# A change to a kernel

A Trainium2 kernel in Tile for eight cores. Each change is traced through the code before it is run; then its result is given, and at the end why.

## The inputs

From the reference program:

~~~python
D_MODEL = 2048
BATCH = 1
SEQ = 256
DEPTH = 4
GRID_W = 64
CTX_LEN = 256
N_MIXERS = 3
EPS = 1e-6
F_GROUPS = 4
M_HEADS = 8
M_DQK = D_MODEL // (2 * M_HEADS)
M_DV = D_MODEL // M_HEADS
M_QK = M_HEADS * M_DQK
M_V = M_HEADS * M_DV
M_CHUNK = 64
M_IN = 2 * M_QK + 3 * M_V + 4 * M_HEADS
A_HEADS = 16
A_KV = 4
A_HD = 128
A_GROUP = A_HEADS // A_KV
A_Q = A_HEADS * A_HD
A_KVW = A_KV * A_HD
A_IN = 2 * A_Q + 2 * A_KVW
A_BLOCK = 128
A_ROT_AXIS = A_HD // 2
ROPE_THETA = 10000.0
N_FNET = (DEPTH + 2) // 3
N_MLSTM = (DEPTH + 1) // 3
N_ATTN = DEPTH // 3
kernel_name = 'hybrid_fnet_mlstm_gqa_prefix_dit'
_drawn_inputs = setup_float32
def setup_float32(seed: int = 0) -> dict:
    key = jax.random.key(0)
    ks = jax.random.split(key, 20)
    D = D_MODEL
    nrm = lambda k, shape, s: jax.random.normal(k, shape, jnp.float32) * s
    f_bias = jnp.linspace(3.0, 6.0, M_HEADS, dtype=jnp.float32)
    base = jnp.stack([jnp.zeros_like(f_bias), f_bias, jnp.zeros_like(f_bias), f_bias])
    b_gate = (base[None] + nrm(ks[11], (N_MLSTM, 4, M_HEADS), 0.1)).reshape(N_MLSTM, 4 * M_HEADS)
    return {
        'x': nrm(ks[0], (BATCH, SEQ, D), 1.0),
        'c': nrm(ks[1], (BATCH, D), 1.0),
        'ctx': nrm(ks[2], (BATCH, CTX_LEN, D), 1.0),
        'c_ctx': nrm(ks[3], (D,), 1.0),
        'ada_w': nrm(ks[4], (DEPTH, D, 3 * D), 0.5 * D ** -0.5),
        'ada_b': nrm(ks[5], (DEPTH, 3 * D), 0.01),
        'norm_g': 1.0 + nrm(ks[6], (DEPTH, D), 0.02),
        'fnet_w_gate': nrm(ks[7], (N_FNET, D, D), D ** -0.5),
        'fnet_w_out': nrm(ks[8], (N_FNET, D, D), D ** -0.5),
        'mlstm_w_in': nrm(ks[9], (N_MLSTM, D, M_IN), D ** -0.5),
        'mlstm_b_gate': b_gate,
        'mlstm_hn': 1.0 + nrm(ks[12], (N_MLSTM, M_V), 0.02),
        'mlstm_w_out': nrm(ks[13], (N_MLSTM, M_V, D), M_V ** -0.5),
        'attn_w_in': nrm(ks[14], (N_ATTN, D, A_IN), D ** -0.5),
        'attn_qn': 1.0 + nrm(ks[15], (N_ATTN, A_HD), 0.02),
        'attn_kn': 1.0 + nrm(ks[16], (N_ATTN, A_HD), 0.02),
        'attn_w_out': nrm(ks[17], (N_ATTN, A_Q, D), A_Q ** -0.5),
        'final_g': 1.0 + nrm(ks[18], (D,), 0.02),
    }
def setup_float32(seed=0):
    import zlib
    import numpy as np
    out = dict(_drawn_inputs(seed))
    spreads = {}
    factors = {'ada_b': 3.548,
     'norm_g': 4.366,
     'mlstm_hn': 8.0,
     'attn_qn': 8.0,
     'attn_kn': 8.0,
     'final_g': 2.84}
    for name, (base, spread) in spreads.items():
        noise = np.random.default_rng([zlib.crc32(name.encode()), seed]).standard_normal(out[name].shape)
        drawn = base * np.exp(spread * noise) if base else spread * noise
        out[name] = __import__('jax').numpy.asarray(drawn.astype(out[name].dtype))
    for name, factor in factors.items():
        out[name] = (out[name] * factor).astype(out[name].dtype)
    return out
def setup_inputs():
    return {k: jnp.asarray(v).astype(jnp.bfloat16) for k, v in setup_float32(0).items()}
~~~

## The kernel

This version passes the check below. Parts that the changes do not touch are left out, as marked.

~~~python
import numpy as np
import concourse.bass as bass
from concourse import mybir
F32 = mybir.dt.float32
F16 = mybir.dt.float16
BF16 = mybir.dt.bfloat16
AF = mybir.ActivationFunctionType
OP = mybir.AluOpType
AX = mybir.AxisListType
D = 2048
KT = 16
P = 128
T = 256
GROUPS = [list(range(8))]
EPS = 1e-6
MID_SCALE = 1.0 / 64.0
def input_shard_spec():
    cols = ("core_a", "core_b", "hbm")
    return {
        "x": (None, None, cols),
        "ctx": (None, None, cols),
        "norm_g": (None, cols),
        "fnet_w_gate": (None, None, cols),
        "fnet_w_out": (None, None, cols),
        "mlstm_hn": (None, cols),
        "mlstm_w_out": (None, None, cols),
        "attn_w_out": (None, None, cols),
    }
def _hi_lo(a):
    hi = a.astype(np.float16)
    lo = (a - hi.astype(np.float64)).astype(np.float16)
    return hi, lo
def _constants(nc):
    c = {}
    c["ident32"] = nc.inline_tensor(np.eye(P, dtype=np.float32), name="c_ident32")
# ... lines 36 to 39 left out
    for par in range(2):
        sl = slice(256 * par, 256 * par + 256)
        halves.append(np.concatenate([np.cos(ang)[:, sl], np.sin(ang)[:, sl]], axis=1))
    td = np.stack(halves)
    hi, lo = _hi_lo(td)
    c["td_hi"] = nc.inline_tensor(hi, name="c_td_hi")
    c["td_lo"] = nc.inline_tensor(lo, name="c_td_lo")
    t = np.arange(256)
    angt = 2 * np.pi * ((t[:, None] * t[None, :]) % 256) / 256
    tt = np.concatenate([np.cos(angt), -np.sin(angt)], axis=1)
    hi, lo = _hi_lo(tt)
    c["tt_hi"] = nc.inline_tensor(hi, name="c_tt_hi")
    c["tt_lo"] = nc.inline_tensor(lo, name="c_tt_lo")
# ... lines 53 to 62 left out
    c["cos"] = nc.inline_tensor(np.cos(ra).astype(np.float32), name="c_cos")
    c["sin"] = nc.inline_tensor(np.sin(ra).astype(np.float32), name="c_sin")
    c["onehot"] = nc.inline_tensor(np.eye(8, dtype=np.float32), name="c_onehot")
    return c
def kernel(tc, ins, outs):
    nc = tc.nc
    cst = _constants(nc)
    pid = nc.sync.partition_id()
# ... lines 71 to 85 left out
    ):
        def psA(shape=(P, 512), dt=F32):
            return pa.tile(list(shape), dt, name="psA", tag="A")
        def psB(shape=(P, 512), dt=F32):
            return pb.tile(list(shape), dt, name="psB", tag="B")
        def psC(shape=(P, 512), dt=F32):
            return pc.tile(list(shape), dt, name="psC", tag="C")
        def load(pool, shape, dt, src, name, eng=None, tag=None):
            t = pool.tile(list(shape), dt, name=name, **({"tag": tag} if tag else {}))
            (eng or nc.sync).dma_start(out=t[:], in_=src)
            return t
        mm = nc.tensor.matmul
        ident32 = load(cp, [P, P], F32, cst["ident32"][:, :], "ident32", nc.scalar)
        ident16 = load(cp, [P, P], F16, cst["ident16"][:, :], "ident16", nc.scalar)
        ccol = cp.tile([P, 2, KT], BF16, name="ccol")
        nc.scalar.dma_start(out=ccol[:, 0, :], in_=ins["c"][0].rearrange("(p k) -> p k", p=P))
        nc.scalar.dma_start(out=ccol[:, 1, :], in_=ins["c_ctx"].rearrange("(p k) -> p k", p=P))
        xin = {}
        for s, nm in (("C", "ctx"), ("L", "x")):
            xin[s] = load(kp, [P, 2, 256], BF16, ins[nm][0].rearrange("(b p) f -> p b f", p=P), "xin" + s, tag="xin" + s)
        prow = cp.tile([16, 256], BF16, name="prow")
# ... lines 107 to 113 left out
        def load_ada(i, j):
            t = ap_.tile([P, KT, 256], BF16, name=f"ada{i}{j}", tag="ada")
            nc.sync.dma_start(
                out=t[:],
                in_=ins["ada_w"][i].rearrange("(p k) c -> p k c", k=KT)[:, :, bass.ds(pid * 256 + j * D, 256)],
            )
            ada_chunks[i, j] = t
        def load_w(src, n, name, tag=None, eng=None):
            return load(wp, [P, KT, n], BF16, src, name, eng, tag)
        kview = lambda a: a.rearrange("(k p) c -> p k c", p=P)
        load_ada(0, 1)
        load_ada(0, 0)
        wg0 = load_w(kview(ins["fnet_w_gate"][0]), 256, "wg0", tag="wg")
        td_hi = load(cp, [P, 4, 512], F16, cst["td_hi"][bass.ds(pid % 2, 1), :, :].rearrange("o (k p) c -> p (o k) c", p=P), "td_hi")
        td_lo = load(cp, [P, 4, 512], F16, cst["td_lo"][bass.ds(pid % 2, 1), :, :].rearrange("o (k p) c -> p (o k) c", p=P), "td_lo", tag="td_lo")
        tt_hi = load(cp, [P, 2, 512], F16, cst["tt_hi"].rearrange("(k p) c -> p k c", p=P), "tt_hi")
        tt_lo = load(cp, [P, 2, 512], F16, cst["tt_lo"].rearrange("(k p) c -> p k c", p=P), "tt_lo")
        load_ada(0, 2)
        wo0 = load_w(kview(ins["fnet_w_out"][0]), 256, "wo0", tag="wo")
        ones32 = cp.tile([P, P], F32, name="ones32")
        nc.vector.memset(ones32[:], 1.0)
        mhalf = cp.tile([P, 8], F32, name="mhalf")
        nc.gpsimd.memset(mhalf[:], -0.5)
        ident16b = cp.tile([P, P], BF16, name="ident16b")
        nc.vector.tensor_copy(out=ident16b[:], in_=ident16[:])
        pcol = cp.tile([P, 2, 16], F32, name="pcol")
# ... lines 140 to 143 left out
        fgcol = cp.tile([P, 2], F32, name="fgcol")
# ... lines 145 to 148 left out
        sc = cp.tile([P, KT, 4], F16, name="sc")
        th = cp.tile([P, 2, KT], F32, name="cth")
        sc32 = cp.tile([P, 2, KT], F32, name="sc32")
# ... lines 152 to 157 left out
        SI = {"L": 0, "C": 1}
        adav = {}
        def ada(i, j):
            w = ada_chunks[i, j]
            ps = psC()
            for m in range(2):
                for k in range(KT):
                    mm(ps[:, m * 4:m * 4 + 4], w[:, k, m * 128:(m + 1) * 128], sc[:, k, :], start=(k == 0), stop=(k == KT - 1))
            v = cp.tile([P, 2, 2], F32, name=f"adav{i}{j}")
            lo = sp.tile([P, 2, 2], F32, name="adalo")
            pv = ps[:, 0:8].rearrange("p (m h s) -> p m h s", m=2, h=2)
            nc.vector.tensor_copy(out=lo[:], in_=pv[:, :, 1, :])
            nc.vector.tensor_tensor(out=v[:], in0=pv[:, :, 0, :], in1=lo[:], op=OP.add)
            for m in range(2):
                nc.vector.tensor_scalar(out=v[:, m, :], in0=v[:, m, :], scalar1=pcol[:, m, i * 3 + j:i * 3 + j + 1], scalar2=(1.0 if j == 1 else 0.0), op0=OP.add, op1=OP.add)
                if j == 1:
                    nc.vector.tensor_scalar(out=v[:, m, :], in0=v[:, m, :], scalar1=pcol[:, m, 12 + i:13 + i], scalar2=None, op0=OP.mult)
            adav[i, j] = v
        xT = {}
        for s in "CL":
            xT[s] = kp.tile([P, 2, T], F32, name="xT" + s)
# ... lines 179 to 182 left out
            nc.vector.tensor_copy(out=xT[s][:], in_=pt[:])
        def gather(pairs, stream):
            with tc.collective(replica_groups=GROUPS, shared_outs=[o[:] for o, _ in pairs], sems=len(pairs), stream=stream) as cc:
                incs = []
                for (o, a), sem in zip(pairs, cc.sems):
                    incs.append(cc.remote_dma_broadcast_einops(o[:], a[:], remote_sem=sem, repeat="R p f -> S p R f"))
                for (o, a), sem, n in zip(pairs, cc.sems, incs):
                    cc.wait_inc(sem, n, acquire=[o[:]])
        def row_rstd(s):
            sq = f2.tile([P, 2, T], F32, name="sq", tag="F")
            nc.scalar.activation(out=sq[:], in_=xT[s][:], func=AF.Square)
            ps = psC()
            for b in range(2):
                for m in range(2):
                    mm(ps[:, b:b + 1], sq[:, m, b * 128:(b + 1) * 128], ones32[:, 0:1], start=(m == 0), stop=(m == 1))
            st = sp.tile([P, 2], F32, name="st" + s)
            nc.vector.tensor_copy(out=st[:], in_=ps[:, 0:2])
            sts = sp.tile([P, 8, 2], F32, name="sts" + s)
            gather([(sts, st)], s)
            ms = sp.tile([P, 2], F32, name="ms" + s)
            nc.vector.tensor_reduce(out=ms[:], in_=sts[:].rearrange("p r b -> p b r"), axis=AX.X, op=OP.add)
            nc.vector.tensor_scalar(out=ms[:], in0=ms[:], scalar1=1.0 / D, scalar2=EPS, op0=OP.mult, op1=OP.add)
            rs = sp.tile([P, 2], F32, name="rs" + s)
            nc.gpsimd.tensor_tensor(out=rs[:], in0=ms[:], in1=mhalf[:, 0:2], op=OP.pow)
            dg = s1.tile([P, 2, P], F32, name="dg" + s)
            for b in range(2):
                nc.vector.tensor_scalar(out=dg[:, b, :], in0=ident32[:], scalar1=rs[:, b:b + 1], scalar2=None, op0=OP.mult)
            pr = psB()
            mm(pr[:, 0:256], ones32[:], dg[:].rearrange("p b t -> p (b t)"), start=True, stop=True)
            return pr
        def bcast2(ap, n):
            return ap.rearrange("p (o t) -> p o t", o=1).broadcast_to([P, n, 256])
        def make_h(i, s, lo):
            pr = row_rstd(s)
            t = f2.tile([P, 2, T], F32, name="ht", tag="F")
            nc.vector.tensor_tensor(out=t[:], in0=xT[s][:], in1=bcast2(pr[:, 0:256], 2), op=OP.mult)
            hi = s1.tile([P, 512], F16, name="hi" + s)
            si = SI[s]
            a, b = adav[i, 1], adav[i, 0]
            if not lo:
                for m in range(2):
                    nc.vector.tensor_scalar(out=hi[:, m * 256:(m + 1) * 256], in0=t[:, m, :], scalar1=a[:, m, si:si + 1], scalar2=b[:, m, si:si + 1], op0=OP.mult, op1=OP.add)
                H = evp.tile([P, 8, 512], F16, name="Hh" + s)
                gather([(H, hi)], s)
                return H, None
            for m in range(2):
                nc.vector.tensor_scalar(out=t[:, m, :], in0=t[:, m, :], scalar1=a[:, m, si:si + 1], scalar2=b[:, m, si:si + 1], op0=OP.mult, op1=OP.add)
            return split_gather(t, s, "H")
        def split_gather(t, s, nm):
            hi = s1.tile([P, 512], F16, name="hi" + s)
            lw = s1.tile([P, 512], F16, name="lw" + s)
            tf = t[:].rearrange("p m t -> p (m t)")
            nc.scalar.activation(out=hi[:], in_=tf, func=AF.Copy)
            nc.vector.tensor_tensor(out=lw[:], in0=tf, in1=hi[:], op=OP.subtract)
            H = evp.tile([P, 8, 512], F16, name=nm + "h" + s, tag="Hh" + s)
            L = evp.tile([P, 8, 512], F16, name=nm + "l" + s, tag="Hl" + s)
            gather([(H, hi), (L, lw)], s)
            return H, L
        def kslice(H, k, a=0, n=256):
            o = (k % 2) * 256 + a
            return H[:, k // 2, o:o + n]
        def proj_T(w, c0, H, L, ps_ap):
            parts = [H] if L is None else [H, L]
            n = len(parts) * KT
            q = 0
            for h in parts:
                for k in range(KT):
                    mm(ps_ap, w[:, k, c0:c0 + 128], kslice(h, k), start=(q == 0), stop=(q == n - 1))
                    q += 1
        def silu2(ps_ap, name):
            th = f2.tile([P, 512], F32, name="zth", tag="F")
            nc.scalar.activation(out=th[:], in_=ps_ap, func=AF.Tanh, scale=0.5)
            z = f2.tile([P, 512], F32, name=name, tag="F")
            nc.vector.scalar_tensor_tensor(out=z[:], in0=th[:], scalar=1.0, in1=ps_ap, op0=OP.add, op1=OP.mult)
            return z
        def residual(i, s, w, H, L, gscale):
            g = adav[i, 2]
            si = SI[s]
            gs = sp.tile([P, 2], F32, name="gs" + s)
            nc.vector.tensor_scalar(out=gs[:], in0=g[:, :, si], scalar1=gscale, scalar2=None, op0=OP.mult)
            ps = psA()
            for m in range(2):
                proj_T(w, m * 128, H, L, ps[:, m * 256:(m + 1) * 256])
            for m in range(2):
                nc.vector.scalar_tensor_tensor(out=xT[s][:, m, :], in0=ps[:, m * 256:(m + 1) * 256], scalar=gs[:, m:m + 1], in1=xT[s][:, m, :], op0=OP.mult, op1=OP.add)
        grp = (pid_v // 2) * 2
        RS512 = float(1.0 / np.sqrt(512.0))
        def fnet_mid(s, H, L, wg):
            both = L is not None
            hg = s1.tile([P, 2, 512], F16, name="hg", tag="hg")
            nc.vector.tensor_copy(out=hg[:], in_=H[:, bass.ds(grp, 2), :])
            srcs = [hg]
            if both:
                lg = s1.tile([P, 2, 512], F16, name="lg", tag="lg")
                nc.vector.tensor_copy(out=lg[:], in_=L[:, bass.ds(grp, 2), :])
            psz = psA()
            for m in range(2):
                proj_T(wg, m * 128, H, L, psz[:, m * 256:(m + 1) * 256])
            zz = silu2(psz[:], "zz" + s)
            passes = [(hg, td_hi)] + ([(lg, td_hi), (hg, td_lo)] if both else [])
            ph, pl = [], []
            for b in range(2):
                ps = psA()
                n = len(passes) * 4
                q = 0
                for hsrc, tab in passes:
                    for k in range(4):
                        mm(ps[:], kslice(hsrc, k, b * 128, 128), tab[:, k, :], start=(q == 0), stop=(q == n - 1))
                        q += 1
                h = sp.tile([P, 512], F16, name=f"ph{b}", tag=f"q{b}")
                nc.scalar.activation(out=h[:], in_=ps[:], func=AF.Copy, scale=RS512)
                ph.append(h)
                if both:
                    l = sp.tile([P, 512], F16, name=f"pl{b}", tag=f"q{2 + b}")
                    nc.vector.scalar_tensor_tensor(out=l[:], in0=ps[:], scalar=RS512, in1=h[:], op0=OP.mult, op1=OP.subtract)
                    pl.append(l)
            passes = [(ph, tt_hi)] + ([(pl, tt_hi), (ph, tt_lo)] if both else [])
            psy = psA()
            for m in range(2):
                n = len(passes) * 4
                q = 0
                for src, tab in passes:
                    for b in range(2):
                        for cs in range(2):
                            mm(psy[:, m * 256:(m + 1) * 256], src[b][:, cs * 256 + m * 128:cs * 256 + m * 128 + 128], tab[:, b, cs * 256:cs * 256 + 256], start=(q == 0), stop=(q == n - 1))
                            q += 1
            c0 = 0.5 / 16.0 * MID_SCALE
            if both:
                t = f2.tile([P, 2, T], F32, name="ht", tag="F")
                nc.vector.scalar_tensor_tensor(out=t[:].rearrange("p m t -> p (m t)"), in0=psy[:], scalar=c0, in1=zz[:], op0=OP.mult, op1=OP.mult)
                return split_gather(t, s, "M")
            hi = s1.tile([P, 512], F16, name="hi" + s)
            nc.vector.scalar_tensor_tensor(out=hi[:], in0=psy[:], scalar=c0, in1=zz[:], op0=OP.mult, op1=OP.mult)
            M = evp.tile([P, 8, 512], F16, name="Mh" + s, tag="Hh" + s)
            gather([(M, hi)], s)
            return M, None
        ada(0, 1)
        ada(0, 0)
        HH = {s: make_h(0, s, True) for s in "CL"}
        load_ada(1, 1)
        load_ada(1, 0)
        mw = ins["mlstm_w_in"][0].rearrange("(k p) c -> p k c", p=P)
        wgt = load_w(mw[:, :, 6144:6176], 32, "wgt")
        wqk = wp.tile([P, KT, 256], BF16, name="wqk", tag="wqk")
        nc.sync.dma_start(out=wqk[:, :, 0:128], in_=mw[:, :, bass.ds(pid * 128, 128)])
        nc.sync.dma_start(out=wqk[:, :, 128:256], in_=mw[:, :, bass.ds(pid * 128 + 1024, 128)])
        wvo = wp.tile([P, KT, 512], BF16, name="wvo")
        nc.sync.dma_start(out=wvo[:, :, 0:256], in_=mw[:, :, bass.ds(pid * 256 + 2048, 256)])
        nc.sync.dma_start(out=wvo[:, :, 256:512], in_=mw[:, :, bass.ds(pid * 256 + 4096, 256)])
        wz1 = load_w(mw[:, :, bass.ds(pid * 256 + 6176, 256)], 256, "wz1", tag="wz1")
        load_ada(1, 2)
        wo1 = load_w(kview(ins["mlstm_w_out"][0]), 256, "wo1")
# ... lines 335 to 343 left out
        MM = {s: fnet_mid(s, *HH[s], wg0) for s in "CL"}
        ada(0, 2)
        ada(1, 1)
# ... lines 347 to 350 left out
        load_ada(2, 1)
        load_ada(2, 0)
        aw = ins["attn_w_in"][0].rearrange("(k p) c -> p k c", p=P)
        wkv2 = wp.tile([P, KT, 256], BF16, name="wkv2")
        kvc = (pid // 2) * 128
        nc.sync.dma_start(out=wkv2[:, :, 0:128], in_=aw[:, :, bass.ds(kvc + 2048, 128)])
        nc.sync.dma_start(out=wkv2[:, :, 128:256], in_=aw[:, :, bass.ds(kvc + 2560, 128)])
        wq2 = load_w(aw[:, :, bass.ds(pid * 256, 256)], 256, "wq2", tag="wg")
        wz2 = load_w(aw[:, :, bass.ds(pid * 256 + 3072, 256)], 256, "wz2")
        load_ada(2, 2)
        wo2 = load_w(kview(ins["attn_w_out"][0]), 256, "wo2", tag="wo")
        st = {}
        def mlstm_mid(s, H, L):
            lat = s == "L"
            psg = psC()
            for b in range(2):
                q = 0
                for h in (H, L):
                    for k in range(KT):
                        mm(psg[:, b * 32:(b + 1) * 32], kslice(h, k, b * 128, 128), wgt[:, k, :], start=(q == 0), stop=(q == 2 * KT - 1))
                        q += 1
            g = sp.tile([P, 2, 32], F32, name="g")
            nc.vector.tensor_tensor(out=g[:], in0=psg[:, 0:64].rearrange("p (b c) -> p b c", b=2), in1=bgate[:].rearrange("p (o c) -> p o c", o=1).broadcast_to([P, 2, 32]), op=OP.add)
            nc.vector.tensor_tensor(out=g[:].rearrange("p b (q h) -> p (b q) h", h=8), in0=g[:].rearrange("p b (q h) -> p (b q) h", h=8), in1=oneh[:].rearrange("p (o h) -> p o h", o=1).broadcast_to([P, 8, 8]), op=OP.mult)
            gs = sp.tile([P, 2, 4], F32, name="gsel")
# ... lines 376 to 378 left out
            ab = sp.tile([P, 2, 2], F32, name="ab")
# ... lines 380 to 382 left out
            lf = sp.tile([P, 2, 2], F32, name="lf")
# ... lines 384 to 394 left out
            bc = kp.tile([P, 6], F32, name="bc" + s)
            nc.vector.tensor_copy(out=bc[:], in_=psb[:, 0:6])
            u = kp.tile([P, 2, 2], F32, name="u" + s)
# ... lines 398 to 402 left out
            ur = f2.tile([1, 512], F32, name="ur", tag="F")
            nc.scalar.activation(out=ur[:], in_=psr[0:1, :], func=AF.Copy)
            M = f2.tile([1, 512], F32, name="Mrow", tag="F")
# ... lines 406 to 408 left out
            if not lat:
                m0 = kp.tile([1, 2], F32, name="m0")
# ... lines 411 to 413 left out
                uc = kp.tile([P, 2, 2], F32, name="uc")
# ... lines 415 to 420 left out
            fl = sp.tile([P, 4], F32, name="fl")
# ... lines 422 to 431 left out
            qk_h = kp.tile([P, 512], F16, name="qkh" + s, tag="xin" + s)
            qk_l = kp.tile([P, 512], F16, name="qkl" + s, tag="qkl" + s)
# ... lines 434 to 436 left out
            v = kp.tile([P, 2, 257], F16, name="v" + s)
            nc.vector.memset(v[:, :, 256:257], 1.0)
            so = s1.tile([P, 2, 256], F32, name="so")
            zz = s1.tile([P, 2, 256], F32, name="zz1")
# ... lines 441 to 450 left out
            thz = f2.tile([P, 512], F32, name="zth", tag="F")
# ... lines 452 to 458 left out
            plos = {ss: s1.tile([P, 2, 2, 256], F16, name="plo" + ss, tag=("hg" if ss == s else "lg")) for ss in {b_[0]: 0 for b_ in blocks}}
            for (ss, sb) in blocks:
# ... lines 461 to 466 left out
                p32 = f2.tile([P, 2, 256], F32, name="p32", tag="F")
                p16 = sp.tile([P, 2, 256], F16, name=f"p16{ss}{sb}", tag=f"q{(ss == s) * 2 + sb}")
                E = f2.tile([P, 2, 256], F32, name="E", tag="F")
# ... lines 470 to 492 left out
            mid = s1.tile([P, 2, 256], F16, name="mtok")
            for b in range(2):
                nums = []
                for d in range(2):
# ... lines 497 to 508 left out
                    dn = sp.tile([P, 1], F32, name=f"dn{d}")
                    da = sp.tile([P, 1], F32, name=f"da{d}")
# ... lines 511 to 513 left out
                    rd = sp.tile([P, 1], F32, name=f"rd{d}")
                    nc.vector.reciprocal(out=rd[:], in_=dn[:])
                    nums.append((pn, rd))
                h = f1.tile([P, 256], F32, name="hh", tag="G")
# ... lines 518 to 520 left out
                sq = f1.tile([P, 256], F32, name="hsq", tag="G")
                ssq = sp.tile([P, 1], F32, name="hss")
                nc.scalar.activation(out=sq[:], in_=h[:], func=AF.Square, accum_out=ssq[:])
                nc.vector.tensor_scalar(out=ssq[:], in0=ssq[:], scalar1=0.25 / 256.0, scalar2=EPS, op0=OP.mult, op1=OP.add)
                rr = sp.tile([P, 1], F32, name="hrr")
# ... lines 526 to 531 left out
            hi = s1.tile([P, 512], F16, name="hi" + s)
            nc.vector.tensor_scalar(out=hi[:], in0=pt[:].rearrange("p m t -> p (m t)"), scalar1=0.25, scalar2=None, op0=OP.mult)
            Mv = evp.tile([P, 8, 512], F16, name="Mh" + s, tag="Hh" + s)
            gather([(Mv, hi)], s)
            return Mv
        for s in "CL":
            MM[s] = mlstm_mid(s, *HH[s])
# ... lines 539 to 544 left out
        wg3 = load_w(kview(ins["fnet_w_gate"][1]), 256, "wg3", tag="wqk")
        load_ada(3, 1)
        load_ada(3, 0)
        load_ada(3, 2)
        wo3 = load_w(kview(ins["fnet_w_out"][1]), 256, "wo3", tag="wz1")
        tabs = cp.tile([P, 2, 4, 2, 64], F32, name="tabs", tag="td_lo")
        def rope_tab(nb, qi):
            t = tabs[:, qi, :, :, :]
            nv = nb[:].rearrange("p (f w) -> p f w", w=2)
            for w in range(2):
                gb = nv[:, :, w].rearrange("p (o f) -> p o f", o=1).broadcast_to([P, 2, 64])
                nc.gpsimd.tensor_tensor(out=t[:, w * 2, :, :], in0=cosT[:], in1=gb, op=OP.mult)
                nc.gpsimd.tensor_tensor(out=t[:, w * 2 + 1, :, :], in0=sinT[:], in1=gb, op=OP.mult)
            return t
        qtab = rope_tab(qnb, 0)
        ktab = rope_tab(knb, 1)
        kT = kp.tile([P, 512], F16, name="kT", tag="qklC")
        v2 = kp.tile([P, 4, 128], F16, name="v2", tag="xinC")
        qT = kp.tile([P, 2, 256], F16, name="qT", tag="qklL")
        def head_rstd(src_list):
            n = len(src_list)
            ss = sp.tile([P, 3], F32, name="qss")
            for i_, a in enumerate(src_list):
                junk = sp.tile([P, P], F32, name="qjunk")
                nc.scalar.activation(out=junk[:], in_=a, func=AF.Square, accum_out=ss[:, i_:i_ + 1])
            nc.vector.tensor_scalar(out=ss[:, 0:n], in0=ss[:, 0:n], scalar1=1.0 / 128, scalar2=EPS, op0=OP.mult, op1=OP.add)
            r = sp.tile([P, 3], F32, name="qr")
            nc.gpsimd.tensor_tensor(out=r[:, 0:n], in0=ss[:, 0:n], in1=mhalf[:, 0:n], op=OP.pow)
            return r
        H = HH["C"][0]
        for b in range(2):
            ps = psA()
            for k in range(KT):
                mm(ps[:, 0:256], kslice(H, k, b * 128, 128), wkv2[:, k, :], start=(k == 0), stop=(k == KT - 1))
            nc.scalar.activation(out=v2[:, 2 + b, :], in_=ps[:, 128:256], func=AF.Copy)
            r = head_rstd([ps[:, 0:128]])
            kk = sp.tile([P, P], F16, name="kk")
# ... lines 582 to 585 left out
        H = HH["L"][0]
        def rope(src, tab, b, nh, r, r0, dst):
            sv = src.rearrange("p (h f w) -> p h f w", h=nh, w=2)
            e, o = sv[:, :, :, 0], sv[:, :, :, 1]
            tb = lambda q: tab[:, q, b, :].rearrange("p (o f) -> p o f", o=1).broadcast_to([P, nh, 64])
            t1 = f1.tile([P, nh, 64], F32, name=f"rt1{nh}", tag="G")
            t2 = f1.tile([P, nh, 64], F32, name=f"rt2{nh}", tag="G")
            res = f1.tile([P, nh, 64, 2], F32, name=f"rres{nh}", tag="G")
            nc.vector.tensor_tensor(out=t1[:], in0=e, in1=tb(0), op=OP.mult)
            nc.vector.tensor_tensor(out=t2[:], in0=o, in1=tb(3), op=OP.mult)
            nc.vector.tensor_tensor(out=res[:, :, :, 0], in0=t1[:], in1=t2[:], op=OP.subtract)
            nc.vector.tensor_tensor(out=t1[:], in0=e, in1=tb(1), op=OP.mult)
            nc.vector.tensor_tensor(out=t2[:], in0=o, in1=tb(2), op=OP.mult)
            nc.vector.tensor_tensor(out=res[:, :, :, 1], in0=t1[:], in1=t2[:], op=OP.add)
            for h in range(nh):
                nc.vector.tensor_scalar(out=dst[:, h, :], in0=res[:, h, :, :].rearrange("p f w -> p (f w)"), scalar1=r[:, r0 + h:r0 + h + 1], scalar2=None, op0=OP.mult)
        for b in range(2):
# ... lines 603 to 609 left out
            qq = sp.tile([P, 2, P], F16, name="qq")
            kk = sp.tile([P, 1, P], F16, name="kkl")
# ... lines 612 to 619 left out
        pz = psA()
        for m in range(2):
            proj_T(wz2, m * 128, H, None, pz[:, m * 256:(m + 1) * 256])
        zz2 = silu2(pz[:], "zz2")
        isc = float(A_SCALE)
        hi = s1.tile([P, 512], F16, name="hiL")
        for h in range(2):
            PT = sp.tile([P, 4, 256], F16, name="PT")
            for b in range(2):
                ps = psA()
                mm(ps[:], qT[:, h, b * 128:(b + 1) * 128], kT[:], start=True, stop=True)
                mx = sp.tile([P, 1], F32, name="mx")
                nc.vector.tensor_reduce(out=mx[:], in_=ps[:], axis=AX.X, op=OP.max)
                nc.vector.tensor_scalar(out=mx[:], in0=mx[:], scalar1=-isc, scalar2=None, op0=OP.mult)
                pr = f1.tile([P, 512], F16, name="pr", tag="G")
                sm = sp.tile([P, 1], F32, name="sm")
                nc.scalar.activation(out=pr[:], in_=ps[:], func=AF.Exp, scale=isc, bias=mx[:], accum_out=sm[:])
                rsm = sp.tile([P, 1], F32, name="rsm")
# ... lines 638 to 647 left out
        M2 = evp.tile([P, 8, 512], F16, name="M2", tag="HhL")
# ... lines 649 to 653 left out
        HL = make_h(3, "L", False)
# ... lines 655 to 657 left out
        pr = row_rstd("L")
        t = f2.tile([P, 2, T], F32, name="ht", tag="F")
        nc.vector.tensor_tensor(out=t[:], in0=xT["L"][:], in1=bcast2(pr[:, 0:256], 2), op=OP.mult)
        fo = f1.tile([P, 2, T], BF16, name="fo", tag="G")
# ... lines 662 to 667 left out
        ot = f1.tile([P, 512], BF16, name="ot", tag="G")
        nc.vector.tensor_copy(out=ot[:], in_=pt[:].rearrange("p b f -> p (b f)"))
        OT = evp.tile([P, 8, 512], BF16, name="OT", tag="HhC")
# ... lines 671 to 676 left out
A_SCALE = 128 ** -0.5
~~~

## The check

Each version is built for the chip and then run in the instruction-level simulator with its race detector on. The run must end, and the outputs must be finite and agree with the reference within bounds. A version can fail by a data race, a semaphore race, a deadlock, NaN or inf, wrong values, a read of memory that it has not written, or a refusal by the build. The simulator fills memory that was never written with NaN and refuses most reads of bytes that still belong to an earlier tile. Tile gives a tile its slot at its first write; tiles of one tag take their slots in the order in which the code first writes them, while other ready work may be reordered; a deadlock over slots is found when the kernel is built.

## Change 1, to the kernel above

~~~diff
--- before.py
+++ after.py
@@ -20,7 +20,6 @@
         "x": (None, None, cols),
         "ctx": (None, None, cols),
         "norm_g": (None, cols),
-        "fnet_w_gate": (None, None, cols),
         "fnet_w_out": (None, None, cols),
         "mlstm_hn": (None, cols),
         "mlstm_w_out": (None, None, cols),
@@ -38,7 +37,7 @@
     ang = 2 * np.pi * ((d[:, None] * d[None, :]) % 512) / 512
     halves = []
     for par in range(2):
-        sl = slice(256 * par, 256 * par + 256)
+        sl = slice(128 * par, 128 * par + 129)
         halves.append(np.concatenate([np.cos(ang)[:, sl], np.sin(ang)[:, sl]], axis=1))
     td = np.stack(halves)
     hi, lo = _hi_lo(td)
@@ -46,7 +45,7 @@
     c["td_lo"] = nc.inline_tensor(lo, name="c_td_lo")
     t = np.arange(256)
     angt = 2 * np.pi * ((t[:, None] * t[None, :]) % 256) / 256
-    tt = np.concatenate([np.cos(angt), -np.sin(angt)], axis=1)
+    tt = np.concatenate([np.cos(angt), -np.sin(angt), np.sin(angt)], axis=1)
     hi, lo = _hi_lo(tt)
     c["tt_hi"] = nc.inline_tensor(hi, name="c_tt_hi")
     c["tt_lo"] = nc.inline_tensor(lo, name="c_tt_lo")
@@ -101,6 +100,7 @@
         nc.scalar.dma_start(out=ccol[:, 0, :], in_=ins["c"][0].rearrange("(p k) -> p k", p=P))
         nc.scalar.dma_start(out=ccol[:, 1, :], in_=ins["c_ctx"].rearrange("(p k) -> p k", p=P))
         xin = {}
+        st0 = cp.tile([P, 4], F32, name="st0")
         for s, nm in (("C", "ctx"), ("L", "x")):
             xin[s] = load(kp, [P, 2, 256], BF16, ins[nm][0].rearrange("(b p) f -> p b f", p=P), "xin" + s, tag="xin" + s)
         prow = cp.tile([16, 256], BF16, name="prow")
@@ -111,25 +111,38 @@
         nc.sync.dma_start(out=prow[12:16, :], in_=ins["norm_g"][:, :])
         fg = load(cp, [1, 256], BF16, ins["final_g"].rearrange("(o c) -> o c", o=1)[:, bass.ds(pid * 256, 256)], "fg")
         ada_chunks = {}
-        def load_ada(i, j):
+        def load_ada(i, j, after=None):
             t = ap_.tile([P, KT, 256], BF16, name=f"ada{i}{j}", tag="ada")
-            nc.sync.dma_start(
-                out=t[:],
-                in_=ins["ada_w"][i].rearrange("(p k) c -> p k c", k=KT)[:, :, bass.ds(pid * 256 + j * D, 256)],
-            )
+            dma(t[:], ins["ada_w"][i].rearrange("(p k) c -> p k c", k=KT)[:, :, bass.ds(pid * 256 + j * D, 256)], after)
             ada_chunks[i, j] = t
-        def load_w(src, n, name, tag=None, eng=None):
-            return load(wp, [P, KT, n], BF16, src, name, eng, tag)
+        def dma(out, in_, after=None):
+            ins_ = nc.sync.dma_start(out=out, in_=in_)
+            if after is not None:
+                tc.add_manual_dep(ins_.ins, after.ins.name, mybir.DependencyInfo(mybir.DependencyClass.Sync, mybir.DependencyReason.DATA), reason="pace")
+            return ins_
+        def load_w(src, n, name, tag=None, after=None):
+            t = wp.tile([P, KT, n], BF16, name=name, **({"tag": tag} if tag else {}))
+            dma(t[:], src, after)
+            return t
+        def load_gate(j, name, tag, after=None):
+            t = wp.tile([P, KT, 256], BF16, name=name, tag=tag)
+            v = ins["fnet_w_gate"][j].rearrange("(k p) c -> p k c", p=P)
+            g0 = (pid // 2) * 512
+            dma(t[:, :, 0:128], v[:, :, bass.ds(g0 + (pid % 2) * 128, 128)], after)
+            dma(t[:, :, 128:256], v[:, :, bass.ds(g0 + 384 - (pid % 2) * 128, 128)], after)
+            return t
+        def load_mix_out(j, name, tag, after=None):
+            t = wp.tile([P, KT, 256], BF16, name=name, tag=tag)
+            v = ins["fnet_w_out"][j].rearrange("(g w) c -> w g c", g=4)
+            tv = t[:].rearrange("p (g q) c -> p g q c", q=4)
+            for q, blk in enumerate((0, 3, 1, 2)):
+                dma(tv[:, :, q, :], v[blk * 128:(blk + 1) * 128, :, :], after)
+            return t
         kview = lambda a: a.rearrange("(k p) c -> p k c", p=P)
         load_ada(0, 1)
         load_ada(0, 0)
-        wg0 = load_w(kview(ins["fnet_w_gate"][0]), 256, "wg0", tag="wg")
-        td_hi = load(cp, [P, 4, 512], F16, cst["td_hi"][bass.ds(pid % 2, 1), :, :].rearrange("o (k p) c -> p (o k) c", p=P), "td_hi")
-        td_lo = load(cp, [P, 4, 512], F16, cst["td_lo"][bass.ds(pid % 2, 1), :, :].rearrange("o (k p) c -> p (o k) c", p=P), "td_lo", tag="td_lo")
-        tt_hi = load(cp, [P, 2, 512], F16, cst["tt_hi"].rearrange("(k p) c -> p k c", p=P), "tt_hi")
-        tt_lo = load(cp, [P, 2, 512], F16, cst["tt_lo"].rearrange("(k p) c -> p k c", p=P), "tt_lo")
-        load_ada(0, 2)
-        wo0 = load_w(kview(ins["fnet_w_out"][0]), 256, "wo0", tag="wo")
+        td_hi = load(cp, [P, 4, 258], F16, cst["td_hi"][bass.ds(pid % 2, 1), :, :].rearrange("o (k p) c -> p (o k) c", p=P), "td_hi")
+        td_lo = load(cp, [P, 4, 258], F16, cst["td_lo"][bass.ds(pid % 2, 1), :, :].rearrange("o (k p) c -> p (o k) c", p=P), "td_lo", tag="td_lo")
         ones32 = cp.tile([P, P], F32, name="ones32")
         nc.vector.memset(ones32[:], 1.0)
         mhalf = cp.tile([P, 8], F32, name="mhalf")
@@ -156,6 +169,7 @@
         nc.vector.tensor_copy(out=scr[:, 0:2, :], in_=sc32[:])
         nc.vector.tensor_tensor(out=scr[:, 2:4, :], in0=sc32[:], in1=scr[:, 0:2, :], op=OP.subtract)
         SI = {"L": 0, "C": 1}
+        anch = {}
         adav = {}
         def ada(i, j):
             w = ada_chunks[i, j]
@@ -188,6 +202,18 @@
                     incs.append(cc.remote_dma_broadcast_einops(o[:], a[:], remote_sem=sem, repeat="R p f -> S p R f"))
                 for (o, a), sem, n in zip(pairs, cc.sems, incs):
                     cc.wait_inc(sem, n, acquire=[o[:]])
+        def rstd_rows(sts, n, nm):
+            ms = sp.tile([P, n], F32, name="ms" + nm)
+            nc.vector.tensor_reduce(out=ms[:], in_=sts[:].rearrange("p r b -> p b r"), axis=AX.X, op=OP.add)
+            nc.vector.tensor_scalar(out=ms[:], in0=ms[:], scalar1=1.0 / D, scalar2=EPS, op0=OP.mult, op1=OP.add)
+            rs = sp.tile([P, n], F32, name="rs" + nm)
+            nc.gpsimd.tensor_tensor(out=rs[:], in0=ms[:], in1=mhalf[:, 0:n], op=OP.pow)
+            dg = s1.tile([P, n, P], F32, name="dg" + nm)
+            for b in range(n):
+                nc.vector.tensor_scalar(out=dg[:, b, :], in0=ident32[:], scalar1=rs[:, b:b + 1], scalar2=None, op0=OP.mult)
+            pr = psB()
+            mm(pr[:, 0:n * 128], ones32[:], dg[:].rearrange("p b t -> p (b t)"), start=True, stop=True)
+            return pr
         def row_rstd(s):
             sq = f2.tile([P, 2, T], F32, name="sq", tag="F")
             nc.scalar.activation(out=sq[:], in_=xT[s][:], func=AF.Square)
@@ -199,23 +225,19 @@
             nc.vector.tensor_copy(out=st[:], in_=ps[:, 0:2])
             sts = sp.tile([P, 8, 2], F32, name="sts" + s)
             gather([(sts, st)], s)
-            ms = sp.tile([P, 2], F32, name="ms" + s)
-            nc.vector.tensor_reduce(out=ms[:], in_=sts[:].rearrange("p r b -> p b r"), axis=AX.X, op=OP.add)
-            nc.vector.tensor_scalar(out=ms[:], in0=ms[:], scalar1=1.0 / D, scalar2=EPS, op0=OP.mult, op1=OP.add)
-            rs = sp.tile([P, 2], F32, name="rs" + s)
-            nc.gpsimd.tensor_tensor(out=rs[:], in0=ms[:], in1=mhalf[:, 0:2], op=OP.pow)
-            dg = s1.tile([P, 2, P], F32, name="dg" + s)
-            for b in range(2):
-                nc.vector.tensor_scalar(out=dg[:, b, :], in0=ident32[:], scalar1=rs[:, b:b + 1], scalar2=None, op0=OP.mult)
-            pr = psB()
-            mm(pr[:, 0:256], ones32[:], dg[:].rearrange("p b t -> p (b t)"), start=True, stop=True)
-            return pr
+            return rstd_rows(sts, 2, s)[:, 0:256]
+        for q, s in enumerate("CL"):
+            for b in range(2):
+                junk = f1.tile([P, 256], F32, name="junk0", tag="G")
+                nc.scalar.activation(out=junk[:], in_=xin[s][:, b, :], func=AF.Square, accum_out=st0[:, q * 2 + b:q * 2 + b + 1])
+        sts0 = cp.tile([P, 8, 4], F32, name="sts0")
+        gather([(sts0, st0)], "C")
         def bcast2(ap, n):
             return ap.rearrange("p (o t) -> p o t", o=1).broadcast_to([P, n, 256])
-        def make_h(i, s, lo):
-            pr = row_rstd(s)
+        def make_h(i, s, lo, rows=None):
+            pr = row_rstd(s) if rows is None else rows
             t = f2.tile([P, 2, T], F32, name="ht", tag="F")
-            nc.vector.tensor_tensor(out=t[:], in0=xT[s][:], in1=bcast2(pr[:, 0:256], 2), op=OP.mult)
+            anch["h", i, s] = nc.vector.tensor_tensor(out=t[:], in0=xT[s][:], in1=bcast2(pr, 2), op=OP.mult)
             hi = s1.tile([P, 512], F16, name="hi" + s)
             si = SI[s]
             a, b = adav[i, 1], adav[i, 0]
@@ -247,8 +269,10 @@
             q = 0
             for h in parts:
                 for k in range(KT):
-                    mm(ps_ap, w[:, k, c0:c0 + 128], kslice(h, k), start=(q == 0), stop=(q == n - 1))
+                    i_ = mm(ps_ap, w[:, k, c0:c0 + 128], kslice(h, k), start=(q == 0), stop=(q == n - 1))
+                    first = i_ if q == 0 else first
                     q += 1
+            return first
         def silu2(ps_ap, name):
             th = f2.tile([P, 512], F32, name="zth", tag="F")
             nc.scalar.activation(out=th[:], in_=ps_ap, func=AF.Tanh, scale=0.5)
@@ -262,7 +286,8 @@
             nc.vector.tensor_scalar(out=gs[:], in0=g[:, :, si], scalar1=gscale, scalar2=None, op0=OP.mult)
             ps = psA()
             for m in range(2):
-                proj_T(w, m * 128, H, L, ps[:, m * 256:(m + 1) * 256])
+                i_ = proj_T(w, m * 128, H, L, ps[:, m * 256:(m + 1) * 256])
+                anch.setdefault(("out", i, s), i_)
             for m in range(2):
                 nc.vector.scalar_tensor_tensor(out=xT[s][:, m, :], in0=ps[:, m * 256:(m + 1) * 256], scalar=gs[:, m:m + 1], in1=xT[s][:, m, :], op0=OP.mult, op1=OP.add)
         grp = (pid_v // 2) * 2
@@ -270,15 +295,11 @@
         def fnet_mid(s, H, L, wg):
             both = L is not None
             hg = s1.tile([P, 2, 512], F16, name="hg", tag="hg")
-            nc.vector.tensor_copy(out=hg[:], in_=H[:, bass.ds(grp, 2), :])
+            anch["hg", s] = nc.vector.tensor_copy(out=hg[:], in_=H[:, bass.ds(grp, 2), :])
             srcs = [hg]
             if both:
                 lg = s1.tile([P, 2, 512], F16, name="lg", tag="lg")
                 nc.vector.tensor_copy(out=lg[:], in_=L[:, bass.ds(grp, 2), :])
-            psz = psA()
-            for m in range(2):
-                proj_T(wg, m * 128, H, L, psz[:, m * 256:(m + 1) * 256])
-            zz = silu2(psz[:], "zz" + s)
             passes = [(hg, td_hi)] + ([(lg, td_hi), (hg, td_lo)] if both else [])
             ph, pl = [], []
             for b in range(2):
@@ -287,15 +308,25 @@
                 q = 0
                 for hsrc, tab in passes:
                     for k in range(4):
-                        mm(ps[:], kslice(hsrc, k, b * 128, 128), tab[:, k, :], start=(q == 0), stop=(q == n - 1))
+                        i_ = mm(ps[:, 0:258], kslice(hsrc, k, b * 128, 128), tab[:, k, :], start=(q == 0), stop=(q == n - 1))
+                        anch.setdefault(("dft", s, both), i_)
                         q += 1
-                h = sp.tile([P, 512], F16, name=f"ph{b}", tag=f"q{b}")
-                nc.scalar.activation(out=h[:], in_=ps[:], func=AF.Copy, scale=RS512)
+                pv = ps[:, 0:258].rearrange("p (c f) -> p c f", c=2)
+                h = sp.tile([P, 2, 2, 128], F16, name=f"ph{b}", tag=f"q{b}")
+                views = [pv[:, :, 0:128], pv[:, :, 128:0:-1]]
+                for m in range(2):
+                    nc.scalar.activation(out=h[:, m, :, :], in_=views[m], func=AF.Copy, scale=RS512)
                 ph.append(h)
                 if both:
-                    l = sp.tile([P, 512], F16, name=f"pl{b}", tag=f"q{2 + b}")
-                    nc.vector.scalar_tensor_tensor(out=l[:], in0=ps[:], scalar=RS512, in1=h[:], op0=OP.mult, op1=OP.subtract)
+                    l = sp.tile([P, 2, 2, 128], F16, name=f"pl{b}", tag=f"q{2 + b}")
+                    for m in range(2):
+                        nc.vector.scalar_tensor_tensor(out=l[:, m, :, :], in0=views[m], scalar=RS512, in1=h[:, m, :, :], op0=OP.mult, op1=OP.subtract)
                     pl.append(l)
+            psz = psA()
+            for m in range(2):
+                i_ = proj_T(wg, m * 128, H, L, psz[:, m * 256:(m + 1) * 256])
+                anch.setdefault(("z", s, both), i_)
+            zz = silu2(psz[:], "zz" + s)
             passes = [(ph, tt_hi)] + ([(pl, tt_hi), (ph, tt_lo)] if both else [])
             psy = psA()
             for m in range(2):
@@ -304,7 +335,7 @@
                 for src, tab in passes:
                     for b in range(2):
                         for cs in range(2):
-                            mm(psy[:, m * 256:(m + 1) * 256], src[b][:, cs * 256 + m * 128:cs * 256 + m * 128 + 128], tab[:, b, cs * 256:cs * 256 + 256], start=(q == 0), stop=(q == n - 1))
+                            mm(psy[:, m * 256:(m + 1) * 256], src[b][:, m, cs, :], tab[:, b, (cs + m * cs) * 256:(cs + m * cs) * 256 + 256], start=(q == 0), stop=(q == n - 1))
                             q += 1
             c0 = 0.5 / 16.0 * MID_SCALE
             if both:
@@ -318,20 +349,13 @@
             return M, None
         ada(0, 1)
         ada(0, 0)
-        HH = {s: make_h(0, s, True) for s in "CL"}
-        load_ada(1, 1)
-        load_ada(1, 0)
-        mw = ins["mlstm_w_in"][0].rearrange("(k p) c -> p k c", p=P)
-        wgt = load_w(mw[:, :, 6144:6176], 32, "wgt")
-        wqk = wp.tile([P, KT, 256], BF16, name="wqk", tag="wqk")
-        nc.sync.dma_start(out=wqk[:, :, 0:128], in_=mw[:, :, bass.ds(pid * 128, 128)])
-        nc.sync.dma_start(out=wqk[:, :, 128:256], in_=mw[:, :, bass.ds(pid * 128 + 1024, 128)])
-        wvo = wp.tile([P, KT, 512], BF16, name="wvo")
-        nc.sync.dma_start(out=wvo[:, :, 0:256], in_=mw[:, :, bass.ds(pid * 256 + 2048, 256)])
-        nc.sync.dma_start(out=wvo[:, :, 256:512], in_=mw[:, :, bass.ds(pid * 256 + 4096, 256)])
-        wz1 = load_w(mw[:, :, bass.ds(pid * 256 + 6176, 256)], 256, "wz1", tag="wz1")
-        load_ada(1, 2)
-        wo1 = load_w(kview(ins["mlstm_w_out"][0]), 256, "wo1")
+        rows0 = rstd_rows(sts0, 4, "0")
+        HH = {s: make_h(0, s, True, rows0[:, q * 256:(q + 1) * 256]) for q, s in enumerate("CL")}
+        tt_hi = cp.tile([P, 2, 768], F16, name="tt_hi")
+        tt_lo = cp.tile([P, 2, 768], F16, name="tt_lo")
+        dma(tt_hi[:], cst["tt_hi"].rearrange("(k p) c -> p k c", p=P), anch["h", 0, "L"])
+        dma(tt_lo[:], cst["tt_lo"].rearrange("(k p) c -> p k c", p=P), anch["h", 0, "L"])
+        wg0 = load_gate(0, "wg0", "wg", anch["h", 0, "L"])
         tri = load(cp, [P, 2 * P], F32, cst["tri"][:, :], "tri", nc.scalar)
         mask = load(cp, [P, 512], BF16, cst["mask"][:, :], "mask", nc.scalar)
         cosT = load(cp, [P, 2, 64], F32, cst["cos"].rearrange("(b p) f -> p b f", p=P), "cosT", nc.scalar)
@@ -341,33 +365,41 @@
         hnb = load(cp, [P, 256], BF16, ins["mlstm_hn"][0:1, :].partition_broadcast(P), "hnb", nc.scalar)
         qnb = load(cp, [P, P], BF16, ins["attn_qn"][0:1, :].partition_broadcast(P), "qnb", nc.scalar)
         knb = load(cp, [P, P], BF16, ins["attn_kn"][0:1, :].partition_broadcast(P), "knb", nc.scalar)
-        MM = {s: fnet_mid(s, *HH[s], wg0) for s in "CL"}
+        MM = {}
+        MM["C"] = fnet_mid("C", *HH["C"], wg0)
+        load_ada(0, 2, anch["dft", "C", True])
+        wo0 = load_mix_out(0, "wo0", "wo", anch["dft", "C", True])
+        MM["L"] = fnet_mid("L", *HH["L"], wg0)
         ada(0, 2)
+        mw = ins["mlstm_w_in"][0].rearrange("(k p) c -> p k c", p=P)
+        A = anch["z", "L", True]
+        load_ada(1, 1, A)
+        load_ada(1, 0, A)
+        wgt = load_w(mw[:, :, 6144:6176], 32, "wgt", None, A)
+        wqk = wp.tile([P, KT, 256], BF16, name="wqk", tag="wqk")
+        dma(wqk[:, :, 0:128], mw[:, :, bass.ds(pid * 128, 128)], A)
         ada(1, 1)
         ada(1, 0)
         for s in "CL":
             residual(0, s, wo0, *MM[s], 1.0 / MID_SCALE)
             HH[s] = make_h(1, s, True)
-        load_ada(2, 1)
-        load_ada(2, 0)
-        aw = ins["attn_w_in"][0].rearrange("(k p) c -> p k c", p=P)
-        wkv2 = wp.tile([P, KT, 256], BF16, name="wkv2")
-        kvc = (pid // 2) * 128
-        nc.sync.dma_start(out=wkv2[:, :, 0:128], in_=aw[:, :, bass.ds(kvc + 2048, 128)])
-        nc.sync.dma_start(out=wkv2[:, :, 128:256], in_=aw[:, :, bass.ds(kvc + 2560, 128)])
-        wq2 = load_w(aw[:, :, bass.ds(pid * 256, 256)], 256, "wq2", tag="wg")
-        wz2 = load_w(aw[:, :, bass.ds(pid * 256 + 3072, 256)], 256, "wz2")
-        load_ada(2, 2)
-        wo2 = load_w(kview(ins["attn_w_out"][0]), 256, "wo2", tag="wo")
+        A = anch["out", 0, "C"]
+        dma(wqk[:, :, 128:256], mw[:, :, bass.ds(pid * 128 + 1024, 128)], A)
+        wvo = wp.tile([P, KT, 512], BF16, name="wvo")
+        dma(wvo[:, :, 0:256], mw[:, :, bass.ds(pid * 256 + 2048, 256)], A)
+        A = anch["out", 0, "L"]
+        dma(wvo[:, :, 256:512], mw[:, :, bass.ds(pid * 256 + 4096, 256)], A)
         st = {}
         def mlstm_mid(s, H, L):
             lat = s == "L"
             psg = psC()
+            anch["m", s] = None
             for b in range(2):
                 q = 0
                 for h in (H, L):
                     for k in range(KT):
-                        mm(psg[:, b * 32:(b + 1) * 32], kslice(h, k, b * 128, 128), wgt[:, k, :], start=(q == 0), stop=(q == 2 * KT - 1))
+                        i_ = mm(psg[:, b * 32:(b + 1) * 32], kslice(h, k, b * 128, 128), wgt[:, k, :], start=(q == 0), stop=(q == 2 * KT - 1))
+                        anch["m", s] = anch["m", s] or i_
                         q += 1
             g = sp.tile([P, 2, 32], F32, name="g")
             nc.vector.tensor_tensor(out=g[:], in0=psg[:, 0:64].rearrange("p (b c) -> p b c", b=2), in1=bgate[:].rearrange("p (o c) -> p o c", o=1).broadcast_to([P, 2, 32]), op=OP.add)
@@ -534,19 +566,30 @@
             Mv = evp.tile([P, 8, 512], F16, name="Mh" + s, tag="Hh" + s)
             gather([(Mv, hi)], s)
             return Mv
-        for s in "CL":
-            MM[s] = mlstm_mid(s, *HH[s])
+        aw = ins["attn_w_in"][0].rearrange("(k p) c -> p k c", p=P)
+        wz1 = wp.tile([P, KT, 256], BF16, name="wz1", tag="wz1")
+        MM["C"] = mlstm_mid("C", *HH["C"])
+        A = anch["m", "C"]
+        dma(wz1[:], mw[:, :, bass.ds(pid * 256 + 6176, 256)], A)
+        load_ada(1, 2, A)
+        wo1 = load_w(kview(ins["mlstm_w_out"][0]), 256, "wo1", None, A)
+        wkv2 = wp.tile([P, KT, 256], BF16, name="wkv2")
+        kvc = (pid // 2) * 128
+        dma(wkv2[:, :, 0:128], aw[:, :, bass.ds(kvc + 2048, 128)], A)
+        dma(wkv2[:, :, 128:256], aw[:, :, bass.ds(kvc + 2560, 128)], A)
+        MM["L"] = mlstm_mid("L", *HH["L"])
+        A = anch["m", "L"]
+        load_ada(2, 1, A)
+        load_ada(2, 0, A)
+        wq2 = load_w(aw[:, :, bass.ds(pid * 256, 256)], 256, "wq2", "wg", A)
+        wz2 = load_w(aw[:, :, bass.ds(pid * 256 + 3072, 256)], 256, "wz2", None, A)
+        wo2 = load_w(kview(ins["attn_w_out"][0]), 256, "wo2", "wo", A)
         ada(1, 2)
         ada(2, 1)
         ada(2, 0)
         for s in "CL":
             residual(1, s, wo1, MM[s], None, 1.0)
             HH[s] = make_h(2, s, False)
-        wg3 = load_w(kview(ins["fnet_w_gate"][1]), 256, "wg3", tag="wqk")
-        load_ada(3, 1)
-        load_ada(3, 0)
-        load_ada(3, 2)
-        wo3 = load_w(kview(ins["fnet_w_out"][1]), 256, "wo3", tag="wz1")
         tabs = cp.tile([P, 2, 4, 2, 64], F32, name="tabs", tag="td_lo")
         def rope_tab(nb, qi):
             t = tabs[:, qi, :, :, :]
@@ -571,11 +614,13 @@
             r = sp.tile([P, 3], F32, name="qr")
             nc.gpsimd.tensor_tensor(out=r[:, 0:n], in0=ss[:, 0:n], in1=mhalf[:, 0:n], op=OP.pow)
             return r
+        A = None
         H = HH["C"][0]
         for b in range(2):
             ps = psA()
             for k in range(KT):
-                mm(ps[:, 0:256], kslice(H, k, b * 128, 128), wkv2[:, k, :], start=(k == 0), stop=(k == KT - 1))
+                i_ = mm(ps[:, 0:256], kslice(H, k, b * 128, 128), wkv2[:, k, :], start=(k == 0), stop=(k == KT - 1))
+                A = A or i_
             nc.scalar.activation(out=v2[:, 2 + b, :], in_=ps[:, 128:256], func=AF.Copy)
             r = head_rstd([ps[:, 0:128]])
             kk = sp.tile([P, P], F16, name="kk")
@@ -583,6 +628,9 @@
             pt = psB((P, 512), F16)
             nc.tensor.transpose(pt[:, 0:128], kk[:], ident16[:])
             nc.vector.tensor_copy(out=kT[:, 256 + b * 128:256 + (b + 1) * 128], in_=pt[:, 0:128])
+        load_ada(2, 2, A)
+        load_ada(3, 1, A)
+        wg3 = load_gate(1, "wg3", "wqk", A)
         H = HH["L"][0]
         def rope(src, tab, b, nh, r, r0, dst):
             sv = src.rearrange("p (h f w) -> p h f w", h=nh, w=2)
@@ -619,8 +667,11 @@
             nc.vector.tensor_copy(out=qT[:, :, b * 128:(b + 1) * 128], in_=pt[:, 128:384].rearrange("p (h t) -> p h t", h=2))
         pz = psA()
         for m in range(2):
-            proj_T(wz2, m * 128, H, None, pz[:, m * 256:(m + 1) * 256])
+            anch["z2"] = proj_T(wz2, m * 128, H, None, pz[:, m * 256:(m + 1) * 256])
         zz2 = silu2(pz[:], "zz2")
+        load_ada(3, 0, anch["z2"])
+        load_ada(3, 2, anch["z2"])
+        wo3 = load_mix_out(1, "wo3", "wz1", anch["z2"])
         isc = float(A_SCALE)
         hi = s1.tile([P, 512], F16, name="hiL")
         for h in range(2):
@@ -657,7 +708,7 @@
         residual(3, "L", wo3, M3, None, 1.0 / MID_SCALE)
         pr = row_rstd("L")
         t = f2.tile([P, 2, T], F32, name="ht", tag="F")
-        nc.vector.tensor_tensor(out=t[:], in0=xT["L"][:], in1=bcast2(pr[:, 0:256], 2), op=OP.mult)
+        nc.vector.tensor_tensor(out=t[:], in0=xT["L"][:], in1=bcast2(pr, 2), op=OP.mult)
         fo = f1.tile([P, 2, T], BF16, name="fo", tag="G")
         for m in range(2):
             nc.vector.tensor_scalar(out=fo[:, m, :], in0=t[:, m, :], scalar1=fgcol[:, m:m + 1], scalar2=None, op0=OP.mult)
~~~

### Trace

1. The diff, in order.
- Shard spec: `fnet_w_gate` is no longer column-sharded.
- `td`: 129 columns of cos and of sin per parity, 258 wide. `tt`: cos, -sin, sin, 768 wide.
- `st0` [128,4]; `load_ada`, `load_w` gain `after`; `dma`, `load_gate`, `load_mix_out` are new; `td_hi`, `td_lo` shrink.
- `rstd_rows`, `junk0` (tag "G"), `sts0` and one gather replace layer 0's two row statistics. `make_h` takes `rows`.
- `proj_T` returns its first matmul; `anch` holds anchors.
- `fnet_mid`: 258-column DFT, mirrored view, gate projection moved later, `tt` index changed.
- Weight DMAs move later behind anchors: `tt_*`, `wg0`, `ada02`, `wo0`, layer 1 weights, `wqk`, `wvo`, `wz1`, `wo1`, attention weights, layer 3 weights.
- The final norm takes an already sliced `pr`.

2. Does the half-spectrum still cover a group's 512 frequencies? Parity 0 holds 0..128 and parity 1 holds 128..256. `pv[:, :, 0:128]` gives 0..127 or 128..255. `pv[:, :, 128:0:-1]` gives positions 128 down to 1: for parity 0 these mirror to 384..511, for parity 1 frequencies 256 down to 129 mirror to 256..383. All four blocks appear once.

3. Is the sine's sign right in a mirrored block? cos is even and sin is odd under f -> 512-f. `(cs + m * cs) * 256` gives 0 for cs=0, 256 (-sin) for m=0, cs=1, and 512 (+sin) for m=1, cs=1. The third block of `tt` supplies the flip, and 512+256 = 768 ends inside the table.

4. Do gate and output weights follow that order? For parity 0 `load_gate` takes g0+0 and g0+384; for parity 1, g0+128 and g0+256. The largest end is 1536+384+128 = 2048. On the output side, k = 4g+q is rank 2g+q//2, block q%2, so q = 0..3 holds frequency blocks 0, 3, 1, 2. That is exactly `enumerate((0, 3, 1, 2))`, on row view "(g w) c" with w=512. The orders agree.

5. Is layer 0's statistic equal to the old one? `xin` is [128,2,256], this core's 256 columns for token b*128+p. Column q*2+b of `st0` receives one square sum each for C0, C1, L0, L1, so all four are written before the gather. `sts0` [128,8,4] is reduced over r. `rstd_rows` uses `mhalf[:, 0:4]` of eight written columns, and the matmul writes 4*128 = 512 fp32, exactly the one bank that the Trainium skill's PSUM page allows a matmul output. `rows0[:, 0:256]` goes to C and 256:512 to L. Nothing in `make_h` with `rows` takes another psB.

6. Are new operands legal? The mirrored view is read from PSUM by ScalarE and VectorE at step -1, written as F16 to SBUF; each instruction has one PSUM tensor input. Only the innermost step changes, and dim 0 stays the partition. GpSimd's `pow` uses SBUF operands only. `ps[:, 0:258]` is 1032 bytes of one bank. No conflict appears.

7. Can two accumulation groups clear each other in `psy`? m=0 finishes its 12 (or 4) matmuls before m=1 starts, and start clears bits rather than data, as the same PSUM page says. The first half's sums stay.

8. Do the shared tags survive? `tabs` is 2*4*2*64*4 = 4096 bytes in tag "td_lo", larger than the new 2064-byte `td_lo`; the slot takes the maximum. `td_lo` is last read in layer 0, since layer 3 passes L None. `wg3` follows `wqk`, and `wo3` follows `wz1`, both after layer 1's use. The ada loads stay in the order 01, 00, 02, 11, 10, 12, 21, 20, 22, 31, 30, 32. Pool depths lie in lines left out.

9. Who writes each moved weight before its first read in program order? `wg0`, `tt_hi` and `tt_lo` are written before `fnet_mid("C", ...)`. `ada02` and `wo0` are written before `ada(0, 2)` and `residual(0, ...)`. `wgt` and the first half of `wqk` precede layer 1; the second half of `wqk` and both halves of `wvo` are issued before `mlstm_mid` is called. These close.

10. The next one is `wz1`. Its lines are, in order:
`wz1 = wp.tile([P, KT, 256], BF16, name="wz1", tag="wz1")`
`MM["C"] = mlstm_mid("C", *HH["C"])`
`A = anch["m", "C"]`
`dma(wz1[:], mw[:, :, bass.ds(pid * 256 + 6176, 256)], A)`
The tile object exists before the call, so no Python name error occurs, but its only write is traced after the whole body for C. Does that body read it? The weight's columns 6176..8223 are the z block of `M_IN` = 2048+6144+32 = 8224. In the body, `zz` named "zz1" and `thz` stand outside any condition on `lat`, so both streams compute the z gate. The matmul lines themselves are left out; no printed line elsewhere consumes `wz1`, and its tag is handed to `wo3` later.

11. Could Tile reverse these two? Dependencies are tracked from traced accesses. With the z matmuls of C traced first, the later DMA is a write after a read, so it must follow them. The manual dependency only adds that the DMA waits for the first gate matmul of C; it gives no edge from the DMA to the z matmuls. Thus on every schedule stream C's 16 k-steps per z block read a tile with no earlier write. A tile gets its slot at its first write, so at that read there is not even an assigned slot with contents.

12. Does stream L share this? `MM["L"]` is called after the DMA, so its read has a writer. `wo1`, `ada12` and `wkv2`, issued in the same block, are first read by `residual(1, ...)`, `ada(1, 2)` and the attention projection, all later. Only `wz1` for C is exposed.

13. Remaining places: `wq2`, `wz2`, `wo2` are issued before the attention. `wg3`, `ada22`, `ada31`, `ada30`, `ada32`, `wo3` are issued before layer 3. `bcast2(pr, 2)` at the end receives a 256-wide slice. All close.

14. Weighing: the spectrum halving, its signs and weight permutation hold. The certain fault is the first-stream z projection reading `wz1` ahead of its only load, on every schedule. The expected failure is a read of a never-written tile, whether the builder or the simulator notices it; NaN in the outputs would be the later symptom. The one reservation is that the reading matmul sits in left-out lines, though the unconditional `zz1` tile and the column range leave little room for another use.

Verdict before the run: it reads memory that it has not written, or goes out of bounds (chance of passing: 4 in 100).

### Result

The version read memory that it had not written, or went out of bounds.

~~~text
concourse.bass_interp.WorkerFailure: Worker process crashed during simulation: 1 (exit code 1), 2 (exit code 1), 3 (exit code 1), 4 (exit code 1), 5 (exit code 1), 6 (exit code 1), 7 (exit code 1), 8 (exit code 1)
Worker 1 raised RuntimeError: Attempt to read data for sbuf tensor wz1_1025 (id: 125) accessed memory that's uninitialized
(The other workers' errors are in this exception's `raised`, and on stderr.)
~~~

## Trying a fix

Steps 10 and 11 found this fault: the message's uninitialized `wz1_1025` is the tile `wz1`, read in `mlstm_mid("C", ...)` before its load is traced. The load can precede that call, on an anchor that already exists; `A` still holds `anch["out", 0, "L"]` there.

~~~diff
--- before.py
+++ after.py
@@ -569,7 +569,7 @@
         aw = ins["attn_w_in"][0].rearrange("(k p) c -> p k c", p=P)
         wz1 = wp.tile([P, KT, 256], BF16, name="wz1", tag="wz1")
+        dma(wz1[:], mw[:, :, bass.ds(pid * 256 + 6176, 256)], A)
         MM["C"] = mlstm_mid("C", *HH["C"])
         A = anch["m", "C"]
-        dma(wz1[:], mw[:, :, bass.ds(pid * 256 + 6176, 256)], A)
         load_ada(1, 2, A)
         wo1 = load_w(kview(ins["mlstm_w_out"][0]), 256, "wo1", None, A)
~~~

The load becomes the traced write before both streams' z projections, so those reads wait for it. Its anchor, the first matmul of L's layer 0 residual, needs nothing from `wz1`, and `wo3` takes the tag much later, so no cycle arises and no space is added. The risk left is a second fault in layers 1 to 3, hidden until now by this read; the other loads precede their uses in the printed lines. Chance of passing: 84 in 100.

The patched version passed the check.

The pass confirms that tracing the load ahead of the call gives stream C's read a writer, and that no second fault lay hidden behind it in the simulator; the patched version was not run on a chip. This cures the fault. It gives up one piece of the pacing: `wz1` no longer waits for C's first gate matmul, but only for `anch["out", 0, "L"]`, the anchor of the second half of `wvo`.

## Why change 1 failed

The deciding rule is how Tile tracks the accesses to a tile: a read waits for writes traced before it, and a write traced after it becomes a write after that read. In the kernel before change 1, `load_w` filled `wz1` long before the call, and that order protected the read.

A chip would be harmed too: the code itself puts the load after the read, so stream C's gate would use whatever bytes lay there.

The trace in hindsight. Steps 10 and 11 decided it.

Step 9 holds for the tiles that it lists; `wz1` is not among them. The last sentence of step 11 goes too far: the message reports a read of memory that is uninitialized, so the built kernel had given `wz1` memory, only without contents. The verdict does not rest on that sentence.

The read itself rested on left-out lines, inferred from `zz1` and columns 6176 to 8223; the message settles that doubt. Step 8 left pool depths open; the failing version reached the simulator and the patched version ran to its end, so both load orders build.

To carry over. When a load is moved behind an anchor that a helper function creates inside itself, check whether that same call already reads the loaded tile; a load traced after the call comes after the read.
